# Transformer trunk: latent attention, gated delta-rule layer, convolutional feed-forward layers

A Trainium2 kernel in Tile, and a series of changes to it. Each change is traced through the code, then its result is given.

The trunk keeps the residual stream in four `h` tiles and runs an attention layer, a feed-forward layer, a gated delta-rule layer and a second feed-forward layer. Each weight chunk is loaded from DRAM and split into a high and a low float32r part, and `mm3` adds three matmuls per product in PSUM. In `gdn_layer` a list of weight steps in the sequence of `ORDER` is interleaved with generator tasks, which wait for each other's events and count `m` banks in `used["m"]`. For each block of four heads, `gdn_invert` inverts 32-wide triangular blocks on `nc.gpsimd`, `gdn_merge` joins them to 128-wide inverses in `ut` with matmuls, and `gdn_heads` applies them to `x`. The framework grants tile slots at first write and inserts the semaphores; within this layer the instructions are scheduled manually.

## The inputs

The reference program's inputs, by name, type and shape:

~~~text
x: float32 [1, 256, 2048]
positions: int32 [1, 256]
mla_norm: float32 [1, 2048]
mla_w_in: float32 [1, 2048, 1088]
mla_q_norm: float32 [1, 512]
mla_kv_norm: float32 [1, 512]
mla_w_uq: float32 [1, 512, 3072]
mla_w_ukv: float32 [1, 512, 4096]
mla_w_o: float32 [1, 2048, 2048]
gdn_norm: float32 [1, 2048]
gdn_w_in: float32 [1, 2048, 12352]
gdn_conv_w: float32 [1, 4, 8192]
gdn_a_log: float32 [1, 32]
gdn_dt_bias: float32 [1, 32]
gdn_out_norm: float32 [1, 128]
gdn_w_o: float32 [1, 4096, 2048]
ffn_norm: float32 [2, 2048]
ffn_w_up: float32 [2, 2048, 11264]
ffn_conv_w: float32 [2, 3, 11264]
ffn_conv_b: float32 [2, 11264]
ffn_w_down: float32 [2, 5632, 2048]
final_norm: float32 [2048]
~~~

## The kernel

This version passes the check below. Parts that the changes do not touch are left out, as marked.

~~~python
import math
import numpy as np
import concourse.bacc as _bacc
import concourse.bass as bass
import concourse.tile as tile
from concourse import mybir
from concourse.bass_utils import run_bass_kernel_spmd
F32 = mybir.dt.float32
F32R = mybir.dt.float32r
I32 = mybir.dt.int32
AF = mybir.ActivationFunctionType
ALU = mybir.AluOpType
E = mybir.EngineType
ENGINES = {E.PE, E.Activation, E.DVE, E.Pool, E.SP}
AX = mybir.AxisListType
PSUM = bass.MemoryType.PSUM
DRAM = bass.MemoryType.DRAM
P = 128
T = 256
D = 2048
KD = D // P
EPS = 1e-6
MLA_H = 16
RANK = 512
NOPE = 128
ROPE = 64
QK = NOPE + ROPE
THETA = 10000.0
QKH = 16
VH = 32
KEY = 2048
VAL = 4096
CONV_DIM = 2 * KEY + VAL
DFF = 5632
NFT = 2 * DFF // P
NEG = -3.0e38
WB = 4
ORDER = "q0 v0 q1 z0 v1 q2 z1 v2 q3 o0 z2 v3 o1 q4 z3 v4 o2 q5 z4 v5 q6 o3 z5 q7 v6 o4 z6 v7 o5 z7 o6 o7"
V_MLA = 0
V_GDN = V_MLA + 16
V_FFN = V_GDN + 16
V_FIN = V_FFN + 32
V_QN = V_FIN + 16
V_KVN = V_QN + 4
V_ON = V_KVN + 4
V_FCW = V_ON + 1
V_FCB = V_FCW + 2 * 3 * NFT
V_GCW = V_FCB + 2 * NFT
V_ALOG = V_GCW + 4 * (CONV_DIM // P)
V_DTB = V_ALOG + 1
NV = V_DTB + 1
C_ID = 0
C_TRI = 128
C_REST = 256
C_CMASK = 384
C_FREQ = 512
C_SIGN = 513
C_AB = 514
NCONST = 515
def shape_consts():
    c = np.zeros((P, NCONST), np.float32)
    i = np.arange(P)
    c[:, C_ID:C_ID + P] = np.eye(P)
    c[:, C_TRI:C_TRI + P] = i[:, None] <= i[None, :]
    c[:, C_REST:C_REST + P] = i[:, None] > i[None, :]
    c[:, C_CMASK:C_CMASK + P] = np.where(i[None, :] <= i[:, None], 0.0, NEG)
    f = THETA ** (-np.arange(0, ROPE, 2, dtype=np.float64) / ROPE)
    c[:, C_FREQ] = f.astype(np.float32)[i % 32]
    c[:, C_SIGN] = np.where((i // 32) % 2 == 0, -1.0, 1.0)
    c[:, C_AB] = np.where(i < 96, -1.0, 1.0)
    return c
def bc(ap, pos, n):
    a = ap.unsqueeze(pos)
    s = list(a.shape)
    s[pos] = n
    return a.broadcast_to(s)
class Flow:
    def __init__(self, trunk):
        self.t = trunk
        self.steps, self.tasks, self.events = [], [], set()
        self.now = 0
        self.used = {"acc": 0, "m": 0}
    def step(self, load, products, opens=False, needs=None):
        self.steps.append([load, products, opens, needs, None])
    def banks(self, n):
        while self.used["m"] + n > 4:
            yield 1
        self.used["m"] += n
    def release(self, n, of="m"):
        self.used[of] -= n
    def mark(self, *e):
        self.events.add(e)
    def until(self, *e):
        while e not in self.events:
            yield 1
    def spawn(self, gen, wait=1):
        self.tasks.append([self.now + wait, gen])
    def run_tasks(self):
        for task in list(self.tasks):
            if task[0] <= self.now:
                r = next(task[1], None)
                if r is None:
                    self.tasks.remove(task)
                else:
                    task[0] = self.now + r
# ... lines 106 to 125 left out
class Trunk:
    def __init__(self, tc, d, pools):
        self.tc, self.nc, self.d = tc, tc.nc, d
        self.cp, self.wp, self.hp, self.sp, self.acc, self.mp, self.dp = pools
        self.uid = 0
    def n(self, s):
        self.uid += 1
        return f"{s}_{self.uid}"
    def misc(self):
        return self.mp.tile([P, 512], F32, tag="m", name=self.n("m"))
    def setup(self):
        nc, cp = self.nc, self.cp
        self.const = cp.tile([P, NCONST], F32, name="const")
        self.vec = cp.tile([P, NV], F32, name="vec")
        self.h = [self.hp.tile([P, 4, T], F32, name=f"h{g}", tag=f"h{g}") for g in range(4)]
# ... lines 141 to 147 left out
        for nm, v in (("d", 1.0 / D), ("r", 1.0 / RANK)):
            t = cp.tile([P, P], F32, name=f"ones_{nm}")
# ... lines 150 to 152 left out
        for i, v in enumerate((EPS,)):
            t = cp.tile([P, 1], F32, name=f"eps{i}")
            nc.gpsimd.memset(t, v)
            self.eps[v] = t
        t = cp.tile([P, 1], F32, name="warm")
        nc.scalar.activation(t, self.eps[EPS], AF.Identity)
        self.x2 = [self.hp.tile([P, 4, 2, T], F32R, name=f"x2{g}", tag=f"x2{g}") for g in range(4)]
    def weights(self, src, shape, views=None, split=None):
        return self.split(self.load(src, shape), split or shape, views)
    def load(self, src, shape):
        raw = self.wp.tile([P] + shape, F32, tag="raw", name=self.n("raw"), bufs=5)
        for part, sv in (src if isinstance(src, list) else [(slice(None), src)]):
            self.nc.sync.dma_start(raw[:, :, part], sv)
        return raw
    def split(self, raw, shape, views=None):
        nc = self.nc
        wh = self.wp.tile([P] + shape, F32R, tag="wh", name=self.n("wh"), bufs=WB)
        wl = self.wp.tile([P] + shape, F32R, tag="wl", name=self.n("wl"), bufs=WB)
        for dst, of in views or ((lambda t: t, lambda t: t),):
            nc.scalar.activation(dst(wh), of(raw), AF.Copy)
            nc.vector.tensor_tensor(dst(wl), of(raw), dst(wh).bitcast(F32), ALU.subtract)
        return wh, wl
    def chunk(self, w, r0, c0, nk=2, cols=512, views=None):
        return self.weights(w[r0:r0 + nk * P, c0:c0 + cols].rearrange("(k p) m -> p k m", p=P), [nk, cols], views)
    def mm3(self, ps, ws, xs, start, stop):
        wh, wl = ws
        xh, xl = xs
        mm = self.nc.tensor.matmul
        mm(ps, wh, xh, start=start, stop=False, skip_group_check=True)
        mm(ps, wh, xl, start=False, stop=False, skip_group_check=True)
        mm(ps, wl, xh, start=False, stop=stop, skip_group_check=True)
    def banks(self):
        return [self.acc.tile([P, 512], F32, tag="acc", name=self.n("acc")) for _ in range(2)]
    def columns(self, ps, wt, k0, first, last, xs, nk=2):
        wh, wl = wt
        for k in range(nk):
            xh, xl = xs(k0 + k)
            for n in range(4):
                c = slice(n * P, n * P + P)
                self.mm3(ps[n // 2][:, (n % 2) * T:(n % 2) * T + T],
                         (wh[:, k, c], wl[:, k, c]), (xh, xl),
                         first and k == 0 and n % 2 == 0, last and k == nk - 1)
    def wide(self, w, r0, c0, nk, x2, ps=None, last=True):
        mm = self.nc.tensor.matmul
        first = ps is None
        if first:
            ps = [(self.acc if n % 2 else self.mp).tile([P, 512], F32, tag="acc" if n % 2 else "m",
# ... lines 200 to 210 left out
        return ps
    def x_of(self, k):
        x = self.x2[k // 4][:, k % 4]
        return x[:, 0, :], x[:, 1, :]
    def group_d(self, w, c0, before=None):
        ps = self.banks()
        self.rows(ps, w, 0, c0, KD, self.x_of, before=before)
        return ps
    def rows(self, ps, w, r0, c0, nk, xs, first=True, last=True, before=None):
        for k in range(0, nk, 2):
            if before:
                before(k)
            self.columns(ps, self.chunk(w, r0 + k * P, c0), k, first and k == 0, last and k == nk - 2, xs)
    def norm_begin(self):
        self.sq = self.sp.tile([P, T], F32, tag="sqacc", name=self.n("sqacc"))
    def split_scaled(self, hi, lo, src, w0, tiles):
        nc = self.nc
        for n in tiles:
            nc.scalar.activation(hi[:, n, :], src[:, n, :], AF.Identity, scale=self.vec[:, w0 + n:w0 + n + 1])
        for n in tiles:
            nc.vector.scalar_tensor_tensor(lo[:, n, :], src[:, n, :], self.vec[:, w0 + n:w0 + n + 1],
                                           hi[:, n, :].bitcast(F32), ALU.mult, ALU.subtract)
    def sumsq(self, dst, src, first):
        nc = self.nc
        s = self.sp.tile([P, 4, T], F32, tag="sq4", name=self.n("sq4"))
        nc.gpsimd.tensor_tensor(s, src, src, ALU.mult)
        nc.gpsimd.tensor_tensor(s[:, 0:2, :], s[:, 0:2, :], s[:, 2:4, :], ALU.add)
        if first:
            nc.gpsimd.tensor_tensor(dst, s[:, 0, :], s[:, 1, :], ALU.add)
        else:
            nc.gpsimd.tensor_tensor(s[:, 0, :], s[:, 0, :], s[:, 1, :], ALU.add)
            nc.gpsimd.tensor_tensor(dst, dst, s[:, 0, :], ALU.add)
    def norm_group(self, g, w0):
        self.split_scaled(self.x2[g][:, :, 0, :], self.x2[g][:, :, 1, :], self.h[g], w0 + 4 * g, range(4))
        self.sumsq(self.sq, self.h[g], g == 0)
    def rsqrt(self, dst, sq, ones, eps):
        n = sq.free_size()
        ps = self.misc()
        self.nc.tensor.matmul(ps[:, :n], self.ones[ones], sq, start=True, stop=True)
        self.nc.scalar.activation(dst, ps[:, :n], AF.Sqrt, bias=self.eps[eps])
        self.nc.vector.reciprocal(dst, dst)
    def norm_end(self):
        if self.sq is None:
            return
        self.rstd = self.sp.tile([P, T], F32, tag="rstd", name=self.n("rstd"), bufs=2)
        self.rsqrt(self.rstd, self.sq, "d", EPS)
        self.sq = None
    def residual(self, g, ps):
        for b in range(2):
            hv = self.h[g][:, 2 * b:2 * b + 2, :]
            self.nc.vector.tensor_tensor(hv, ps[b].rearrange("p (n t) -> p n t", t=T), hv, ALU.add)
    def rope_tables(self, pool):
        nc, c = self.nc, self.const
        pi = self.sp.tile([P, T], I32, tag="ropet", name="pos_i", bufs=2)
        nc.gpsimd.dma_start(pi, self.d["positions"].broadcast_to([P, T]))
        a = self.sp.tile([P, T], F32, tag="ropes", name="ang", bufs=2)
        k = self.sp.tile([P, T], F32, tag="ropet", name="angk", bufs=2)
# ... lines 268 to 281 left out
        self.cos = pool.tile([P, T], F32, name="cos")
        self.sin = pool.tile([P, T], F32, name="sin")
# ... lines 284 to 289 left out
    def rope(self, dst, x):
        nc = self.nc
        s = self.sp.tile([P, T], F32, tag="ropes", name=self.n("ropes"), bufs=2)
        t = self.sp.tile([P, T], F32, tag="ropet", name=self.n("ropet"), bufs=2)
        for a, b in ((0, 1), (1, 0), (2, 3), (3, 2)):
            nc.scalar.activation(s[32 * a:32 * a + 32, :], x[32 * b:32 * b + 32, :], AF.Copy)
        nc.vector.tensor_tensor(t, x, self.cos, ALU.mult)
        nc.gpsimd.tensor_tensor(s, s, self.sin, ALU.mult)
        nc.gpsimd.tensor_tensor(dst, t, s, ALU.add)
    def latent(self, ps, w0, nm):
        nc = self.nc
        c = self.mla.tile([P, 4, T], F32, tag="lat", name=f"lat_{nm}")
        hi = self.mla.tile([P, 4, T], F32R, name=f"lath_{nm}")
        lo = self.mla.tile([P, 4, T], F32R, name=f"latl_{nm}")
# ... lines 304 to 306 left out
        s = self.mla.tile([P, T], F32, tag="latsq", name=self.n("latsq"))
        self.sumsq(s, c, True)
        r = self.mla.tile([P, T], F32, tag="latr", name=self.n("latr"))
# ... lines 310 to 347 left out
    def attention(self, b):
# ... lines 349 to 354 left out
        s0 = self.mla.tile([P, 4, P], F32, tag="s0", name=f"s0_{b}")
        s1 = self.mla.tile([P, 4, T], F32, tag="s1", name=f"s1_{b}")
        def score(dst, hh, qs, ke):
            mm(dst, qn[:, hh, qs], kn[:, hh, 0:ke], start=True, stop=False)
            mm(dst, qr[:, hh // 2, qs], kr[:, hh % 2, 0:ke], start=False, stop=True)
# ... lines 360 to 370 left out
        st = self.mla.tile([P, 2, 4], F32, tag="smax", name=f"smax_{b}")
        z = self.mla.tile([P, 2, 4], F32, tag="ssum", name=f"ssum_{b}")
# ... lines 373 to 380 left out
        pt = self.mla.tile([P, 4, 3, P], F32, tag="pt", name=f"pt_{b}")
# ... lines 382 to 386 left out
        oh = self.mla.tile([P, 4, T], F32R, tag="oh", name=f"oh_{b}", bufs=2)
        ol = self.mla.tile([P, 4, T], F32R, tag="ol", name=f"ol_{b}", bufs=2)
# ... lines 389 to 399 left out
    def mla_out(self, b, o, final):
        for g in range(4):
            ps = self.banks()
            self.rows(ps, self.d["mla_w_o"], b * 512, g * 512, 4, o)
            self.residual(g, ps)
            if final is not None:
                self.norm_group(g, final)
    def mla_layer(self, pool):
# ... lines 408 to 410 left out
        def arrive(k):
            g, n = k // 4, k % 4
            self.load_x(g, n)
            self.split_scaled(self.x2[g][:, :, 0, :], self.x2[g][:, :, 1, :], self.h[g], V_MLA + 4 * g, range(n, n + 2))
            if n == 2:
                self.sumsq(self.sq, self.h[g], g == 0)
# ... lines 417 to 431 left out
        krx = pool.tile([P, T], F32, name="krx")
        krr = pool.tile([P, T], F32, name="krr")
        self.kr = pool.tile([P, 2, T], F32, name="kr")
# ... lines 435 to 439 left out
        for nm, shape in (("qn", [4, T]), ("qr", [2, T]), ("kn", [4, T]), ("v", [2, 4, P])):
            setattr(self, nm, [pool.tile([P] + shape, F32, name=f"{nm}{i}") for i in range(2)])
        def heads(b):
            for pr in range(2):
                self.mla_q(b, pr)
            for pr in range(2):
                self.mla_kv(b, pr)
# ... lines 447 to 456 left out
    def ffn_conv(self, layer, ps, tile0):
        nc = self.nc
        u = self.ffn.tile([P, 4, T + 2], F32, tag="u", name=self.n("u"), bufs=2)
        self.norm_end()
        c = self.ffn.tile([P, 4, T], F32, tag="conv", name=self.n("conv"), bufs=4)
# ... lines 462 to 473 left out
    def ffn_pair(self, layer, j):
        nc = self.nc
        w = self.d["ffn_w_up"][layer]
        x2 = lambda k: self.x2[k // 4][:, k % 4]
        g = self.ffn_conv(layer, self.wide(w, 0, j * 512, KD, x2), 4 * j)
        nc.scalar.activation(g, g, AF.Silu)
        u = self.ffn_conv(layer, self.wide(w, 0, DFF + j * 512, KD, x2), DFF // P + 4 * j)
        nc.vector.tensor_tensor(u, u, g, ALU.mult)
        a = self.ffn.tile([P, 4, 2, T], F32R, tag="a", name=self.n("a"), bufs=6)
        nc.scalar.activation(a[:, :, 0, :], u, AF.Copy)
        nc.vector.tensor_tensor(a[:, :, 1, :], u, a[:, :, 0, :].bitcast(F32), ALU.subtract)
        return a
# ... lines 486 to 497 left out
    def ffn_layer(self, layer, pool, final):
        self.ffn = pool
        self.ffn_down(layer, 0, [self.ffn_pair(layer, j) for j in range(5)], None)
        acts = [self.ffn_pair(layer, j) for j in range(5, 11)]
        self.norm_begin()
        self.ffn_down(layer, 5, acts, final)
    def gdn_norms(self, sq):
        nc = self.nc
        yield 4
        yield from self.f.banks(1)
        ps = self.misc()
        nc.tensor.matmul(ps[:, 0:T], self.ones["d"], sq, start=True, stop=True)
        for t in range(2):
            nc.tensor.matmul(ps[:, T + t:T + t + 1], sq[:, t * P:t * P + P], self.ones["d"][:, 0:1], start=True, stop=True)
        yield 1
        nc.scalar.activation(self.rstd, ps[:, 0:T], AF.Sqrt, bias=self.eps[EPS])
        nc.scalar.activation(self.rcol, ps[:, T:T + 2], AF.Sqrt, bias=self.eps[EPS])
        nc.vector.reciprocal(self.rstd, self.rstd)
        nc.vector.reciprocal(self.rcol, self.rcol)
        self.f.release(1)
        self.f.mark("rstd")
    def gdn_gates(self, ps):
        nc = self.nc
        yield from self.f.until("rstd")
        yield 1
        tl = lambda i: self.sp.tile([P, T], F32, tag=("ropes", "ropet")[i % 2], name=f"gate{i}", bufs=2)
        y, e, t, q = tl(0), tl(1), tl(2), tl(3)
        v, c = nc.vector, self.const
        v.tensor_tensor(y, ps[:, 0:T], self.rstd, ALU.mult)
        self.f.release(1)
        v.tensor_scalar(y, y, c[:, C_AB:C_AB + 1], self.vec[:, V_DTB:V_DTB + 1], ALU.mult, ALU.add)
        v.tensor_scalar(e, y, -1.0, None, ALU.mult)
        v.tensor_tensor(e, e, y, ALU.min)
        nc.scalar.activation(e, e, AF.Exp)
        al = self.g.tile([P, 1], F32, name="al")
        nc.scalar.activation(al, self.vec[:, V_ALOG:V_ALOG + 1], AF.Exp)
        yield 1
        v.tensor_scalar(t, e, 2.0, None, ALU.add)
        v.reciprocal(t, t)
        v.tensor_tensor(e, e, t, ALU.mult)
        v.tensor_tensor(t, e, e, ALU.mult)
        v.tensor_scalar(q, t, 2.0 / 17, 2.0 / 15, ALU.mult, ALU.add)
        for m in (13, 11, 9, 7, 5, 3, 1):
            if m in (13, 7):
                yield 1
            v.tensor_tensor(q, q, t, ALU.mult)
            v.tensor_scalar(q, q, 2.0 / m, None, ALU.add)
        yield 1
        v.tensor_tensor(q, q, e, ALU.mult)
        v.scalar_tensor_tensor(y, y, 0.0, q, ALU.max, ALU.add)
        v.tensor_scalar(y, y, al, -1.0, ALU.mult, ALU.mult)
        yield 3
        gt = self.g.tile([P, 2, 64], F32, name="gt")
        yield from self.f.banks(1)
        ps = self.misc()
        for b in range(2):
            nc.tensor.transpose(ps[:, b * P:b * P + P], y[:, b * P:b * P + P], self.ident)
        yield 1
        v.tensor_copy(gt, ps[:, 0:T].rearrange("p (b c) -> p b c", c=P)[:, :, 64:P])
        self.f.release(1)
        nc.scalar.activation(self.beta, gt[:, :, 0:VH], AF.Exp)
        yield 1
        yield from self.f.banks(1)
        ps = self.misc()
        row = self.sp.tile([VH, T], F32, tag="ropes", name="grow", bufs=2)
# ... lines 563 to 568 left out
        for b in range(2):
            v.tensor_scalar(self.cneg[:, 2 * b, :], ps[:, b * VH:b * VH + VH], -1.0, None, ALU.mult)
            v.tensor_tensor(self.cb[:, b, :], ps[:, b * VH:b * VH + VH], gt[:, b, 0:VH], ALU.add)
        v.tensor_copy(self.cneg[:, 1, :], ps[:, 64:64 + VH])
        nc.gpsimd.dma_start(self.grow, row)
        self.f.release(1)
        self.f.mark("gates")
    def gdn_conv(self, ps, tiles, dst):
        nc = self.nc
        yield from self.f.until("rstd")
        self.u_at = (self.u_at + 1) % 2
        u = self.us[self.u_at]
        for b in range(2):
            nc.vector.tensor_tensor(u[:, 2 * b:2 * b + 2, 3:], ps[b].rearrange("p (n t) -> p n t", t=T),
                                    bc(self.rstd, 1, 2), ALU.mult)
        self.f.release(2, "acc")
        yield 1
        for n in range(4):
            w = lambda i: self.vec[:, V_GCW + i * (CONV_DIM // P) + tiles[n]:][:, 0:1]
            nc.scalar.activation(dst[:, n, :], u[:, n, 3:T + 3], AF.Identity, scale=w(3))
            for i in (2, 1, 0):
                nc.vector.scalar_tensor_tensor(dst[:, n, :], u[:, n, i:T + i], w(i), dst[:, n, :], ALU.mult, ALU.add)
            yield 1
        yield 1
        nc.scalar.activation(dst, dst, AF.Silu)
        yield 1
    def gdn_decays(self, b):
        nc = self.nc
        hs = slice(4 * b, 4 * b + 4)
        at = self.g.tile([P, 4, 3, P], F32, tag="at", name=f"at_{b}", bufs=2)
        nl = self.g.tile([P, 4, 2, P], F32, tag="nl", name=f"nl_{b}", bufs=2)
        self.at[b], self.nl[b] = at, nl
        src = self.grow[hs, :].partition_broadcast(P)
        nc.sync.dma_start(at[:, :, 0:2, :].rearrange("p h c i -> p h (c i)"), src)
        nc.sync.dma_start(at[:, :, 2, :], src[:, :, P:T])
        nc.sync.dma_start(nl.rearrange("p h c i -> p h (c i)"), src)
        nc.gpsimd.tensor_tensor(at, at, bc(self.cneg[:, :, hs].rearrange("p c h -> p h c"), 3, P), ALU.add)
        for c in (0, 2):
            nc.gpsimd.affine_select(at[:, :, c, :], at[:, :, c, :], pattern=[[0, 4], [1, P]], base=0,
                                    channel_multiplier=-1, compare_op=ALU.is_ge, fill=-1.0e4)
        nc.gpsimd.tensor_tensor(nl, bc(self.cb[:, :, hs].rearrange("p c h -> p h c"), 3, P), nl, ALU.subtract)
        nc.gpsimd.affine_select(nl, nl, pattern=[[0, 4], [0, 2], [-1, P]], base=0,
                                channel_multiplier=1, compare_op=ALU.is_gt, fill=-1.0e4)
    def gdn_exps(self, b):
        self.nc.scalar.activation(self.at[b], self.at[b], AF.Exp)
        self.nc.scalar.activation(self.nl[b], self.nl[b], AF.Exp)
        self.f.mark("dec", b)
    def gdn_qk(self, b, ps):
        nc = self.nc
        mm = nc.tensor.matmul
        qk = self.g.tile([P, 4, T], F32, tag="qk", name=f"qk_{b}")
        yield from self.gdn_conv(ps, [2 * b, 2 * b + 1, QKH + 2 * b, QKH + 2 * b + 1], qk)
        yield from self.f.until("dec", b)
        at, nl = self.at[b], self.nl[b]
        hs4 = slice(4 * b, 4 * b + 4)
        p21 = self.g.tile([P, 4, P], F32, tag="p21", name=f"p21_{b}", bufs=2)
        sm = self.g.tile([P, 4, 2, 2], F32, tag="sm", name=f"sm_{b}", bufs=2)
        bk = self.g.tile([P, 2, 2, 4], F32, tag="bk", name=f"bk_{b}", bufs=2)
        dk, dq, rk2, rk = (sm[:, i].rearrange("p e c -> p (e c)") for i in range(4))
        self.p21[b], self.bk[b], self.eq[b] = p21, bk, sm[:, 1]
        def grams(e):
            q, k = qk[:, e, :], qk[:, 2 + e, :]
            kk, kq = self.misc(), self.misc()
            for ps, m in ((kk, k), (kq, q)):
                mm(ps[:, 0:T], k[:, 0:P], m, start=True, stop=True)
                mm(ps[:, T:T + P], k[:, P:T], m[:, P:T], start=True, stop=True)
            for c, ps in enumerate((kk, kq)):
                mm(ps[:, 3 * P:4 * P], q[:, c * P:c * P + P], q[:, c * P:c * P + P], start=True, stop=True)
            return kk, kq
        def norms(e, kk, kq):
            hs, es = slice(2 * e, 2 * e + 2), slice(2 * e, 2 * e + 2)
            junk = self.g.tile([P, P], F32, tag="junk", name=f"junk_{b}_{e}")
            for dst, ps, c in ((dk[:, 2 * e:], kk, 0), (dk[:, 2 * e + 1:], kk, 2), (dq[:, 2 * e:], kk, 3),
                               (dq[:, 2 * e + 1:], kq, 3)):
                nc.vector.scalar_tensor_tensor(junk, ps[:, c * P:c * P + P], 1.0, self.ident, ALU.mult, ALU.mult,
                                               accum_out=dst[:, 0:1])
            nc.vector.tensor_scalar(rk2[:, es], dk[:, es], -1.0, -1e-6, ALU.mult, ALU.add)
            nc.vector.reciprocal(rk2[:, es], rk2[:, es])
            for c in range(2):
                nc.vector.scalar_tensor_tensor(nl[:, hs, c, :], bc(kk[:, 2 * c * P:2 * c * P + P], 1, 2),
                                               rk2[:, 2 * e + c:2 * e + c + 1], nl[:, hs, c, :], ALU.mult, ALU.mult)
        def weigh(e, kk, kq):
            hs = slice(2 * e, 2 * e + 2)
            nc.vector.tensor_tensor(p21[:, hs, :], bc(kk[:, P:2 * P], 1, 2), at[:, hs, 1, :], ALU.mult)
            nc.vector.tensor_tensor(at[:, hs].rearrange("p h c i -> p h (c i)"), bc(kq[:, 0:3 * P], 1, 2),
                                    at[:, hs].rearrange("p h c i -> p h (c i)"), ALU.mult)
        yield from self.f.banks(2)
        ps = grams(0)
        yield 1
        norms(0, *ps)
        weigh(0, *ps)
        self.f.release(2)
        yield from self.f.banks(2)
        ps = grams(1)
        yield 1
        norms(1, *ps)
        nc.scalar.activation(rk, rk2, AF.Sqrt, scale=-1.0)
        self.f.mark("sys", b)
        weigh(1, *ps)
        self.f.release(2)
        yield 1
        for i, r in ((0, 3), (1, 2)):
            nc.vector.tensor_tensor(bk[:, i].rearrange("p c (e h) -> p c e h", h=2),
                                    self.beta[:, :, hs4].rearrange("p c (e h) -> p c e h", h=2),
                                    bc(sm[:, r].rearrange("p e c -> p c e"), 3, 2), ALU.mult)
        nc.vector.tensor_scalar(dq, dq, 128 * EPS, 128 * EPS * 1e-6, ALU.mult, ALU.add)
        self.f.mark("kk", b)
    def gdn_decay_line(self):
        yield from self.f.until("gates")
        for b in range(VH // 4):
            if b > 1:
                yield from self.f.until("o", b - 2)
                yield 1
            self.gdn_decays(b)
            self.decays_done += 1
            yield 5
            self.gdn_exps(b)
    def gdn_inverse_line(self):
        for b in range(VH // 4):
            yield from self.f.until("sys", b)
            yield 1
            yield from self.gdn_invert(b)
            yield 2
            self.f.mark("inv", b)
    def gdn_invert(self, b):
        nc = self.nc
        e = nc.gpsimd
        nl = self.nl[b]
        n = self.decays_done
        dr = [self.dp.tile([4, 8, 32, 32], F32, tag=f"inv{i}", name=f"inv{i}_{b}", bufs=2) for i in range(2)]
        t = self.g.tile([32, 32, 32], F32, tag="ti", name=f"ti_{b}")
        tmp = self.g.tile([32, 256], F32, tag="tmp", name=f"tmp_{b}")
        for a in range(4):
            s = slice(32 * a, 32 * a + 32)
            nc.sync.dma_start(dr[0][a].rearrange("s i j -> i s j"), nl[s, :, :, s].rearrange("p h c j -> p (h c) j"))
        nc.sync.dma_start(t, dr[0].rearrange("a s i j -> (a s) i j"))
        e.memset(t.rearrange("p i j -> p (i j)")[:, 0:1024:33], 1.0)
        for i in range(1, 31):
            m = 31 - i
            tv = tmp[:, 0:m * i].rearrange("p (r c) -> p r c", c=i)
            e.tensor_tensor(tv, t[:, i + 1:, i:i + 1].broadcast_to([32, m, i]),
                            t[:, i:i + 1, 0:i].broadcast_to([32, m, i]), ALU.mult)
            e.tensor_tensor(t[:, i + 1:, 0:i], t[:, i + 1:, 0:i], tv, ALU.add)
            if i in (8, 16):
                yield 6
        e.dma_start(dr[1].rearrange("a s i j -> (a s) i j"), t)
        yield 6 + 3 * (self.decays_done - n)
        if b:
            yield from self.f.until("merge", b - 1)
        for a in range(4):
            nc.sync.dma_start(self.tl[32 * a:32 * a + 32, :, 32 * (a % 2):32 * (a % 2) + 32], dr[1][a].rearrange("s i j -> i s j"))
    def gdn_merge(self, b):
        nc = self.nc
        mm = nc.tensor.matmul
        ut, tl = self.ut, self.tl
        nl = self.nl[b].rearrange("p h c j -> p (h c) j")
        quad = [slice(32 * a, 32 * a + 32) for a in range(4)]
        for a, c in enumerate(quad):
            nc.vector.transpose(ut[c, :, c], tl[c, :, quad[a % 2]])
        yield 1
        y = self.g.tile([P, 8, 64], F32, tag="y", name=f"y_{b}")
        yield from self.f.banks(1)
        p1 = self.misc()
        for lo in (0, 64):
            a, c = slice(lo, lo + 32), slice(lo + 32, lo + 64)
            for s in range(8):
                mm(p1[a, s * 32:s * 32 + 32], nl[c, s, a], ut[c, s, c], start=True, stop=True)
        yield 1
        for lo in (0, 64):
            a = slice(lo, lo + 32)
            nc.vector.tensor_copy(y[a, :, 0:32], p1[a, 0:256].rearrange("p (s j) -> p s j", j=32))
        self.f.release(1)
        yield 1
        yield from self.f.banks(1)
        p2 = self.misc()
        for lo in (0, 64):
            a = slice(lo, lo + 32)
            for s in range(8):
                mm(p2[a, s * 32:s * 32 + 32], tl[a, s, 0:32], y[a, s, 0:32], start=True, stop=True)
        yield 1
        for lo in (0, 64):
            a, c = slice(lo, lo + 32), slice(lo + 32, lo + 64)
            nc.vector.tensor_copy(ut[a, :, c], p2[a, 0:256].rearrange("p (s j) -> p s j", j=32))
        self.f.release(1)
        nc.vector.transpose(tl[quad[1], :, quad[0]], ut[quad[0], :, quad[1]])
        yield 1
        yield from self.f.banks(1)
        p4 = self.misc()
        lo, hi = slice(0, 64), slice(64, P)
        v = lambda ps: ps[lo, :].rearrange("p (s j) -> p s j", j=64)
        for s in range(8):
            mm(v(p4)[:, s, :], nl[hi, s, lo], ut[hi, s, hi], start=True, stop=True)
        yield 1
        nc.vector.tensor_copy(y[lo], v(p4))
        self.f.release(1)
        yield 1
        yield from self.f.banks(1)
        p5 = self.misc()
        for s in range(8):
            mm(v(p5)[:, s, :], tl[lo, s, :], y[lo, s, :], start=True, stop=True)
        self.f.mark("merge", b)
        yield 1
        nc.vector.tensor_copy(ut[lo, :, hi], v(p5))
        self.f.release(1)
        yield 1
    def gdn_heads(self, b):
        nc = self.nc
        mm = nc.tensor.matmul
        f = self.f
        yield from f.until("inv", b)
        yield 1
        yield from self.gdn_merge(b)
        yield from f.until("x", b)
        yield 1
        x, at = self.x[b], self.at[b]
        hv = lambda ps: ps.rearrange("p (h c) -> p h c", c=P)
        def solve(t):
            ps = self.misc()
            for h in range(4):
                mm(hv(ps)[:, h, :], self.ut[:, 2 * h + t, :], x[:, t, h, :], start=True, stop=True)
            return ps
        yield from f.banks(1)
        ps = solve(0)
        yield 1
        nc.scalar.activation(x[:, 0], hv(ps), AF.Copy)
        f.release(1)
        yield 1
        yield from f.banks(1)
        ps = self.misc()
        for h in range(4):
            mm(hv(ps)[:, h, :], self.p21[b][:, h, :], x[:, 0, h, :], start=True, stop=True)
        yield 1
        t = self.g.tile([P, 4, P], F32, tag="x1", name=f"x1_{b}")
        nc.vector.tensor_tensor(t, hv(ps), bc(self.bk[b][:, 1, 1, :], 2, P), ALU.mult)
        f.release(1)
        nc.vector.tensor_tensor(x[:, 1], x[:, 1], t, ALU.add)
        yield 1
        yield from f.banks(1)
        ps = solve(1)
        yield 1
        nc.scalar.activation(x[:, 1], hv(ps), AF.Copy)
        f.release(1)
        while self.z_end[b] > f.now + 3:
            yield 1
        yield 1
        s = self.g.tile([P, 2, 4], F32, tag="os", name=f"os_{b}")
        r = self.g.tile([P, 2, 4], F32, tag="or", name=f"or_{b}")
        yield from f.banks(2)
        pss = [self.misc() for _ in range(2)]
        for t in range(2):
            for h in range(4):
# ... lines 820 to 825 left out
        junk = self.g.tile([P, P], F32, tag="osq", name=f"osq_{b}")
# ... lines 827 to 830 left out
        for t in range(2):
            nc.vector.scalar_tensor_tensor(r[:, t, :].rearrange("p (e h) -> p e h", h=2),
                                           s[:, t, :].rearrange("p (e h) -> p e h", h=2), 1.0 / 128,
                                           bc(self.eq[b][:, :, t], 2, 2), ALU.mult, ALU.add)
        nc.scalar.activation(r, r, AF.Sqrt)
        yield 1
        nc.vector.reciprocal(r, r)
        yield from f.until("z", b)
        z = self.z[b]
        for t in range(2):
            for h in range(4):
                nc.vector.scalar_tensor_tensor(z[:, t, h, :], pss[t][:, h * P:h * P + P], r[:, t, h:h + 1], z[:, t, h, :],
                                               ALU.mult, ALU.mult)
            f.release(1)
            if t == 0:
                yield 1
        yield 1
        oh = self.g.tile([P, 4, T], F32R, tag="oh", name=f"gh_{b}", bufs=2)
        ol = self.g.tile([P, 4, T], F32R, tag="ol", name=f"gl_{b}", bufs=2)
# ... lines 850 to 865 left out
    def gdn_v(self, b, ps):
        nc = self.nc
        f = self.f
        vt = self.g.tile([P, 4, T], F32, tag="vt", name=f"vt_{b}")
        yield from self.gdn_conv(ps, [2 * QKH + 4 * b + n for n in range(4)], vt)
        yield from f.until("kk", b)
        if b:
            yield from f.until("o", b - 1)
        x = self.g.tile([P, 2, 4, P], F32, tag="x", name=f"x_{b}")
        self.x[b] = x
        for t in range(2):
            yield from f.banks(1)
            ps = self.misc()
            for n in range(4):
                nc.tensor.transpose(ps[:, n * P:n * P + P], vt[:, n, t * P:t * P + P], self.ident)
            yield 1
            nc.vector.tensor_tensor(x[:, t], ps.rearrange("p (n c) -> p n c", c=P),
                                    bc(self.bk[b][:, 0, t, :], 2, P), ALU.mult)
            f.release(1)
        f.mark("x", b)
    def gdn_z(self, b, ps):
        if b:
            yield from self.f.until("y", b - 1)
        z = self.g.tile([P, 2, 4, P], F32, tag="z", name=f"z_{b}")
        for t in range(2):
            self.nc.scalar.activation(z[:, t].rearrange("p h c -> p (h c)"), ps[t], AF.Silu, scale=self.rcol[:, t:t + 1])
        self.z[b] = z
        self.f.release(2, "acc")
        self.f.mark("z", b)
        return
        yield
    def gdn_residual(self, g, ps, final):
        self.residual(g, ps)
        self.f.release(2, "acc")
        if final is not None:
            if g == 0:
                self.norm_begin()
            self.norm_group(g, final)
        return
        yield
    def gdn_layer(self, pool):
        nc = self.nc
        mm = nc.tensor.matmul
        self.g = pool
        self.decays_done = 0
        self.us = [pool.tile([P, 4, T + 3], F32, name=f"us{i}") for i in range(2)]
        self.u_at = 0
        for u in self.us:
            nc.gpsimd.memset(u[:, :, 0:3], 0.0)
        self.ut = pool.tile([P, 8, P], F32, name="ut")
        self.tl = pool.tile([P, 8, 64], F32, name="tl")
        for t in (self.ut, self.tl):
            nc.gpsimd.memset(t, 0.0)
        self.rcol = pool.tile([P, 2], F32, name="rcol")
        self.beta = pool.tile([P, 2, VH], F32, name="beta")
        self.cneg = pool.tile([P, 3, VH], F32, name="cneg")
        self.cb = pool.tile([P, 2, VH], F32, name="cb")
        self.grow = self.dp.tile([VH, T], F32, name="grow_dram")
        self.rstd = self.sp.tile([P, T], F32, tag="rstd", name="rstd_gdn", bufs=2)
        nb = VH // 4
        for nm in ("at", "nl", "p21", "bk", "eq", "x", "z", "go", "z_end"):
            setattr(self, nm, {})
        f = self.f = Flow(self)
        sq, self.sq = self.sq, None
        w_in, w_o = self.d["gdn_w_in"], self.d["gdn_w_o"]
        rows = lambda w, r, n, c0, c: w[r * P:r * P + n * P, c0:c0 + c].rearrange("(k p) m -> p k m", p=P)
        def products(n, k, xs, start, stop):
            def go(wh, wl):
                if start:
                    n["ps"] = self.banks()
                self.columns(n["ps"], (wh, wl), k, start, stop, xs)
                if stop:
                    f.spawn(n["end"](n["ps"]))
            return go
        def qk(b):
            n = {"end": lambda ps: self.gdn_qk(b, ps)}
            for k in range(0, KD, 2):
                def load(k=k):
                    r = rows(w_in, k, 2, 0, 2 * KEY)
                    return self.load([(slice(i * 256, i * 256 + 256), r[:, :, i * KEY + b * 256:i * KEY + b * 256 + 256])
                                      for i in range(2)], [2, 512])
                f.step(load, products(n, k, self.x_of, k == 0, k == KD - 2), k == 0)
                if b == 0 and k >= KD - 6 and k < KD - 2:
                    gates((k - KD + 6) * 4)
        gate = {}
        def gates(k0):
            def go(wh, wl):
                if k0 == 0:
                    f.used["m"] += 1
                    gate["ps"] = self.misc()
                for k in range(8):
                    self.mm3(gate["ps"][:, 0:T], (wh[:, k, :], wl[:, k, :]), self.x_of(k0 + k), k0 + k == 0, k0 + k == KD - 1)
                if k0:
                    f.spawn(self.gdn_gates(gate["ps"]))
            f.step(lambda: self.load(rows(w_in, k0, 8, CONV_DIM + VAL - 64, P), [8, P]), go)
        def v(b):
            n = {"end": lambda ps: self.gdn_v(b, ps)}
            for k in range(0, KD, 2):
                f.step(lambda k=k: self.load(rows(w_in, k, 2, 2 * KEY + b * 512, 512), [2, 512]),
                       products(n, k, self.x_of, k == 0, k == KD - 2), k == 0)
        def z(b):
            n = {}
            for k in range(0, KD, 2):
                def go(wh, wl, k=k):
                    if k == 0:
                        n["ps"] = self.banks()
                    ps = n["ps"]
                    for kk in range(2):
                        xh, xl = self.x_of(k + kk)
                        for t in range(2):
                            s = slice(t * P, t * P + P)
                            mm(ps[t], xh[:, s], wh[:, kk, :], start=k + kk == 0, stop=False)
                            mm(ps[t], xh[:, s], wl[:, kk, :], start=False, stop=False)
                            mm(ps[t], xl[:, s], wh[:, kk, :], start=False, stop=k + kk == KD - 1)
                    if k == KD - 2:
                        f.spawn(self.gdn_z(b, ps))
                f.step(lambda k=k: self.load(rows(w_in, k, 2, CONV_DIM + b * 512, 512), [2, 512]), go, k == 0)
            self.z_end[b] = len(f.steps)
        def out(b):
            xs = lambda k: (self.go[b][0][:, k, :], self.go[b][1][:, k, :])
            for g in range(4):
                n = {"end": lambda ps, g=g: self.gdn_residual(g, ps, V_FFN + 16 if b == nb - 1 else None)}
                for k in (0, 2):
                    def go(wh, wl, k=k, n=n):
                        products(n, k, xs, k == 0, k == 2)(wh, wl)
                    f.step(lambda k=k, g=g: self.load(rows(w_o, 4 * b + k, 2, g * 512, 512), [2, 512]), go, k == 0, ("y", b))
        for part in ORDER.split():
            {"q": qk, "v": v, "z": z, "o": out}[part[0]](int(part[1]))
        f.spawn(self.gdn_norms(sq), 0)
# ... lines 995 to 999 left out
    def final_group(self, g):
        nc = self.nc
        if g == 0:
            self.y = [self.hp.tile([P, 4, T], F32, name=f"y{i}", tag=f"x2{i}") for i in range(4)]
            self.last_sq = self.sp.tile([P, 4, T], F32, tag="sq4", name="last_sq")
            self.r_last = self.sp.tile([P, 2], F32, tag="rlast", name="rlast")
            self.tc.keep_in_program_order(nc.scalar.activation(self.r_last[:, 0:1], self.eps[EPS], AF.Sqrt))
        if g < 3:
            self.sumsq(self.sq, self.h[g], g == 0)
            for n in range(4):
                c = V_FIN + 4 * g + n
                nc.scalar.activation(self.y[g][:, n, :], self.h[g][:, n, :], AF.Identity, scale=self.vec[:, c:c + 1])
        else:
            for n in (0, 2):
                nc.scalar.activation(self.last_sq[:, n:n + 2, :], self.h[g][:, n:n + 2, :], AF.Square)
    def finish(self):
# ... lines 1016 to 1028 left out
        rc = self.sp.tile([P, T], F32, tag="rstd", name="rstd_last", bufs=2)
# ... lines 1030 to 1045 left out
    def store(self, n, src):
        r = n * P
        self.nc.sync.dma_start(self.d["out"][r:r + src.shape[1] * P, :].rearrange("(c p) t -> p c t", p=P), src)
def body(tc, d):
    from contextlib import ExitStack
    with ExitStack() as es:
        pool = lambda name, bufs=1, **kw: es.enter_context(tc.tile_pool(name=name, bufs=bufs, **kw))
# ... lines 1053 to 1056 left out
        with tc.tile_pool(name="mla", bufs=1) as mp:
            t.mla_layer(mp)
        with tc.tile_pool(name="ffn0", bufs=1) as fp:
            t.ffn_layer(0, fp, lambda g: t.norm_group(g, V_GDN))
        with tc.tile_pool(name="gdn", bufs=1) as gp:
            with tc.manual_schedule(engines=ENGINES):
                t.gdn_layer(gp)
        with tc.tile_pool(name="ffn1", bufs=1) as fp:
# ... lines 1065 to 1084 left out
def kernel(**inputs):
    ins = layout(inputs)
    nc = _bacc.Bacc("TRN2", target_bir_lowering=False, num_devices=1)
    d = {k: nc.dram_tensor(f"in_{k}_dram", v.shape, mybir.dt.from_np(v.dtype), kind="ExternalInput").ap()
         for k, v in ins.items()}
    d["out"] = nc.dram_tensor("out_0_dram", (D, T), F32, kind="ExternalOutput").ap()
    with tile.TileContext(nc, schedule_with_timeline_sim=True) as tc:
        body(tc, d)
    r = run_bass_kernel_spmd(nc, [{f"in_{k}_dram": v for k, v in ins.items()}], core_ids=[0])
    return np.ascontiguousarray(r.results[0]["out_0_dram"].T)[None]
~~~

## The check

Each version is built for the chip and then run in the instruction-level simulator with its race detector on. The run must end, and the outputs must be finite and agree with the reference within bounds. A version can fail by a data race (a PSUM bank conflict among them), a semaphore race, a deadlock, NaN or inf, wrong values, a read of memory that it has not written, or a refusal by the build. The simulator fills memory that was never written with NaN and refuses most reads of bytes that still belong to an earlier tile. Tile gives a tile its slot at its first write; tiles of one tag take their slots in the order in which the code first writes them, while other ready work may be reordered; a deadlock over slots is found when the kernel is built.

## Change 1, to the kernel above

~~~diff
--- before.py
+++ after.py
@@ -36,6 +36,7 @@
 NEG = -3.0e38
 WB = 4
 ORDER = "q0 v0 q1 z0 v1 q2 z1 v2 q3 o0 z2 v3 o1 q4 z3 v4 o2 q5 z4 v5 q6 o3 z5 q7 v6 o4 z6 v7 o5 z7 o6 o7"
+IL = 18
 V_MLA = 0
 V_GDN = V_MLA + 16
 V_FFN = V_GDN + 16
@@ -546,7 +547,7 @@
         v.tensor_tensor(q, q, e, ALU.mult)
         v.scalar_tensor_tensor(y, y, 0.0, q, ALU.max, ALU.add)
         v.tensor_scalar(y, y, al, -1.0, ALU.mult, ALU.mult)
-        yield 3
+        yield 1
         gt = self.g.tile([P, 2, 64], F32, name="gt")
         yield from self.f.banks(1)
         ps = self.misc()
@@ -589,7 +590,6 @@
             for i in (2, 1, 0):
                 nc.vector.scalar_tensor_tensor(dst[:, n, :], u[:, n, i:T + i], w(i), dst[:, n, :], ALU.mult, ALU.add)
             yield 1
-        yield 1
         nc.scalar.activation(dst, dst, AF.Silu)
         yield 1
     def gdn_decays(self, b):
@@ -642,7 +642,7 @@
                                (dq[:, 2 * e + 1:], kq, 3)):
                 nc.vector.scalar_tensor_tensor(junk, ps[:, c * P:c * P + P], 1.0, self.ident, ALU.mult, ALU.mult,
                                                accum_out=dst[:, 0:1])
-            nc.vector.tensor_scalar(rk2[:, es], dk[:, es], -1.0, -1e-6, ALU.mult, ALU.add)
+            nc.vector.tensor_scalar(rk2[:, es], dk[:, es], 1e-6, None, ALU.add)
             nc.vector.reciprocal(rk2[:, es], rk2[:, es])
             for c in range(2):
                 nc.vector.scalar_tensor_tensor(nl[:, hs, c, :], bc(kk[:, 2 * c * P:2 * c * P + P], 1, 2),
@@ -662,7 +662,7 @@
         ps = grams(1)
         yield 1
         norms(1, *ps)
-        nc.scalar.activation(rk, rk2, AF.Sqrt, scale=-1.0)
+        nc.scalar.activation(rk, rk2, AF.Sqrt)
         self.f.mark("sys", b)
         weigh(1, *ps)
         self.f.release(2)
@@ -680,7 +680,6 @@
                 yield from self.f.until("o", b - 2)
                 yield 1
             self.gdn_decays(b)
-            self.decays_done += 1
             yield 5
             self.gdn_exps(b)
     def gdn_inverse_line(self):
@@ -688,20 +687,19 @@
             yield from self.f.until("sys", b)
             yield 1
             yield from self.gdn_invert(b)
-            yield 2
             self.f.mark("inv", b)
     def gdn_invert(self, b):
         nc = self.nc
         e = nc.gpsimd
         nl = self.nl[b]
-        n = self.decays_done
         dr = [self.dp.tile([4, 8, 32, 32], F32, tag=f"inv{i}", name=f"inv{i}_{b}", bufs=2) for i in range(2)]
+        for a in range(4):
+            s = slice(32 * a, 32 * a + 32)
+            e.dma_start(dr[0][a].rearrange("s i j -> i s j"), nl[s, :, :, s].rearrange("p h c j -> p (h c) j"))
         t = self.g.tile([32, 32, 32], F32, tag="ti", name=f"ti_{b}")
         tmp = self.g.tile([32, 256], F32, tag="tmp", name=f"tmp_{b}")
-        for a in range(4):
-            s = slice(32 * a, 32 * a + 32)
-            nc.sync.dma_start(dr[0][a].rearrange("s i j -> i s j"), nl[s, :, :, s].rearrange("p h c j -> p (h c) j"))
-        nc.sync.dma_start(t, dr[0].rearrange("a s i j -> (a s) i j"))
+        e.dma_start(t, dr[0].rearrange("a s i j -> (a s) i j"))
+        e.tensor_scalar(t, t, -1.0, None, ALU.mult)
         e.memset(t.rearrange("p i j -> p (i j)")[:, 0:1024:33], 1.0)
         for i in range(1, 31):
             m = 31 - i
@@ -710,13 +708,13 @@
                             t[:, i:i + 1, 0:i].broadcast_to([32, m, i]), ALU.mult)
             e.tensor_tensor(t[:, i + 1:, 0:i], t[:, i + 1:, 0:i], tv, ALU.add)
             if i in (8, 16):
-                yield 6
+                yield IL // 3
         e.dma_start(dr[1].rearrange("a s i j -> (a s) i j"), t)
-        yield 6 + 3 * (self.decays_done - n)
+        yield IL // 3 - 1
         if b:
             yield from self.f.until("merge", b - 1)
         for a in range(4):
-            nc.sync.dma_start(self.tl[32 * a:32 * a + 32, :, 32 * (a % 2):32 * (a % 2) + 32], dr[1][a].rearrange("s i j -> i s j"))
+            e.dma_start(self.tl[32 * a:32 * a + 32, :, 32 * (a % 2):32 * (a % 2) + 32], dr[1][a].rearrange("s i j -> i s j"))
     def gdn_merge(self, b):
         nc = self.nc
         mm = nc.tensor.matmul
@@ -736,7 +734,7 @@
         yield 1
         for lo in (0, 64):
             a = slice(lo, lo + 32)
-            nc.vector.tensor_copy(y[a, :, 0:32], p1[a, 0:256].rearrange("p (s j) -> p s j", j=32))
+            nc.vector.tensor_scalar(y[a, :, 0:32], p1[a, 0:256].rearrange("p (s j) -> p s j", j=32), -1.0, None, ALU.mult)
         self.f.release(1)
         yield 1
         yield from self.f.banks(1)
@@ -759,7 +757,7 @@
         for s in range(8):
             mm(v(p4)[:, s, :], nl[hi, s, lo], ut[hi, s, hi], start=True, stop=True)
         yield 1
-        nc.vector.tensor_copy(y[lo], v(p4))
+        nc.vector.tensor_scalar(y[lo], v(p4), -1.0, None, ALU.mult)
         self.f.release(1)
         yield 1
         yield from self.f.banks(1)
@@ -791,29 +789,23 @@
         ps = solve(0)
         yield 1
         nc.scalar.activation(x[:, 0], hv(ps), AF.Copy)
-        f.release(1)
-        yield 1
-        yield from f.banks(1)
+        yield 1
         ps = self.misc()
         for h in range(4):
             mm(hv(ps)[:, h, :], self.p21[b][:, h, :], x[:, 0, h, :], start=True, stop=True)
         yield 1
         t = self.g.tile([P, 4, P], F32, tag="x1", name=f"x1_{b}")
         nc.vector.tensor_tensor(t, hv(ps), bc(self.bk[b][:, 1, 1, :], 2, P), ALU.mult)
-        f.release(1)
-        nc.vector.tensor_tensor(x[:, 1], x[:, 1], t, ALU.add)
-        yield 1
-        yield from f.banks(1)
+        nc.vector.tensor_tensor(x[:, 1], x[:, 1], t, ALU.subtract)
+        yield 1
         ps = solve(1)
         yield 1
         nc.scalar.activation(x[:, 1], hv(ps), AF.Copy)
-        f.release(1)
         while self.z_end[b] > f.now + 3:
             yield 1
         yield 1
         s = self.g.tile([P, 2, 4], F32, tag="os", name=f"os_{b}")
         r = self.g.tile([P, 2, 4], F32, tag="or", name=f"or_{b}")
-        yield from f.banks(2)
         pss = [self.misc() for _ in range(2)]
         for t in range(2):
             for h in range(4):
@@ -907,7 +899,6 @@
         nc = self.nc
         mm = nc.tensor.matmul
         self.g = pool
-        self.decays_done = 0
         self.us = [pool.tile([P, 4, T + 3], F32, name=f"us{i}") for i in range(2)]
         self.u_at = 0
         for u in self.us:
~~~

The change makes `rk2` positive, moves the negations to `t`, `y` and the `x[:, 1]` update, issues the inversion's DMAs from `nc.gpsimd`, shortens several yields, and drops some bank calls in `gdn_heads`. Two things are to be checked: whether every consumer of `nl` and `bk` applies the sign that `rk2` now carries, and whether `used["m"]` in `gdn_heads` stays equal to the `m` banks still awaiting reads.

The lines for `rk2` now give +1/(dk + 1e-6), so `nl` holds +A, where the inverse of I + A is wanted. `gdn_invert` adds products of its input N and so inverts I − N; `e.tensor_scalar(t, t, -1.0, None, ALU.mult)` makes N = −A. `gdn_merge` needs −T22·A21·T11, and `p1` and `p4`, its two products with `nl`, are each negated once into `y`. `bk[:, 1]` carries positive `rk2`, and its update became `ALU.subtract`. `rk` is the root of a positive number. Every printed consumer is flipped once.

`f.banks(1)` adds 1 before `solve(0)`, and three tiles follow, each read before the next. The `pss` pair adds nothing yet releases 2, so `used["m"]` loses 1 per block and is not the live count. It only paces issue: a slot is granted after its old tile's reads. Once `gdn_heads` runs, of the printed users only `pss` waits for later matmuls, those of `z`, and it holds 2 of 4 slots. Tiles of `grams` and `gdn_v` are read one yield after their matmuls, so no circle closes.

Verdict: it passes the check.

Result: the version passed the check.

## Change 2, on top of change 1

~~~diff
--- before.py
+++ after.py
@@ -35,7 +35,7 @@
 NFT = 2 * DFF // P
 NEG = -3.0e38
 WB = 4
-ORDER = "q0 v0 q1 z0 v1 q2 z1 v2 q3 o0 z2 v3 o1 q4 z3 v4 o2 q5 z4 v5 q6 o3 z5 q7 v6 o4 z6 v7 o5 z7 o6 o7"
+ORDER = "q0 v0 q1 z0 v1 q2 z1 v2 q3 o0 z2 v3 o1 q4 z3 v4 o2 q5 z4 v5 o3 q6 z5 v6 q7 o4 z6 v7 o5 z7 o6 o7"
 IL = 18
 V_MLA = 0
 V_GDN = V_MLA + 16
@@ -789,23 +789,29 @@
         ps = solve(0)
         yield 1
         nc.scalar.activation(x[:, 0], hv(ps), AF.Copy)
-        yield 1
+        f.release(1)
+        yield 1
+        yield from f.banks(1)
         ps = self.misc()
         for h in range(4):
             mm(hv(ps)[:, h, :], self.p21[b][:, h, :], x[:, 0, h, :], start=True, stop=True)
         yield 1
         t = self.g.tile([P, 4, P], F32, tag="x1", name=f"x1_{b}")
         nc.vector.tensor_tensor(t, hv(ps), bc(self.bk[b][:, 1, 1, :], 2, P), ALU.mult)
+        f.release(1)
         nc.vector.tensor_tensor(x[:, 1], x[:, 1], t, ALU.subtract)
         yield 1
+        yield from f.banks(1)
         ps = solve(1)
         yield 1
         nc.scalar.activation(x[:, 1], hv(ps), AF.Copy)
+        f.release(1)
         while self.z_end[b] > f.now + 3:
             yield 1
         yield 1
         s = self.g.tile([P, 2, 4], F32, tag="os", name=f"os_{b}")
         r = self.g.tile([P, 2, 4], F32, tag="or", name=f"or_{b}")
+        yield from f.banks(2)
         pss = [self.misc() for _ in range(2)]
         for t in range(2):
             for h in range(4):
~~~

The change reorders the later parts of `ORDER` and puts back the `f.release` and `f.banks` calls between the stages of `gdn_heads`. Two things are to be checked: whether every bank counted into `used["m"]` by `gdn_heads` is released exactly once after its last read is issued, and whether `qk`, `vt` and `us` are free of pending readers when `v6` and `q7` write them in the new order.

The counter in `gdn_heads` goes +1 before `solve(0)` and −1 after the copy into `x[:, 0]`, +1 and −1 around the `p21` product and its read into `t`, and +1 and −1 around `solve(1)` and its copy. `f.banks(2)` then adds 2, and the `pss` loop runs `f.release(1)` twice, each time after that tile's four multiplies into `z`. The sum is 0 per block, and each release stands behind the last printed read.

`self.u_at = (self.u_at + 1) % 2` alternates, and `q` and `v` parts now alternate throughout `ORDER`, so `q` parts use `us[1]` and `v` parts `us[0]`. A convolution issues its last read of `u` four yields after writing it; `q6` and `q7` end 24 steps apart, `v5` and `v6` 32. The readers of `qk_6` and `vt_5` hang on event `o` of block 4. `o3` carries `("y", 3)`, and 32 steps run from its first to `v6`'s last, 40 to `q7`'s, against 17 printed yields in `gdn_heads` from `inv` to `pss`. `inv` of 4 itself takes 26 printed yields from `o` of 2, and `o2`'s first step stands 32 before `o3`'s. The framework also holds each write behind the earlier reads.

Verdict: it passes the check.

Result: the version passed the check.

## Change 3, to the kernel above

~~~diff
--- before.py
+++ after.py
@@ -736,7 +736,7 @@
         yield 1
         for lo in (0, 64):
             a = slice(lo, lo + 32)
-            nc.vector.tensor_copy(y[a, :, 0:32], p1[a, 0:256].rearrange("p (s j) -> p s j", j=32))
+            nc.vector.tensor_scalar(y[a, :, 0:32], p1[a, 0:256].rearrange("p (s j) -> p s j", j=32), -1.0, None, ALU.mult)
         self.f.release(1)
         yield 1
         yield from self.f.banks(1)
@@ -759,7 +759,7 @@
         for s in range(8):
             mm(v(p4)[:, s, :], nl[hi, s, lo], ut[hi, s, hi], start=True, stop=True)
         yield 1
-        nc.vector.tensor_copy(y[lo], v(p4))
+        nc.vector.tensor_scalar(y[lo], v(p4), -1.0, None, ALU.mult)
         self.f.release(1)
         yield 1
         yield from self.f.banks(1)
~~~

The change replaces the two `tensor_copy` evacuations of `p1` and `p4` into `y` in `gdn_merge` with multiplications by -1.0. Two things are to be checked: whether the sign that `norms` gives `nl` makes the negated `y` yield the off-diagonal blocks of the inverse in `ut`, and whether both `tensor_scalar` reads cover the elements the matmuls wrote and precede the banks' reuse.

`rk2` is still the reciprocal of `dk` times -1.0 plus -1e-6, hence −1/(dk + 1e-6), and `norms` multiplies it into `nl`. So `nl` holds N = −A. `gdn_invert` sets the diagonal to 1.0 and adds products of N, which gives the 32-wide blocks of the inverse of I − N. The block below the diagonal of that inverse is T21 = T22·N21·T11, with a plus. `p1` holds the transpose of T22·N21, and `p2` multiplies it by T11 transposed. With -1.0 applied on the way into `y`, `ut[a, :, c]` receives −T21. The `p4` stage flips again, with 64-wide factors that are already wrong.

The reads themselves are complete: `p1[a, 0:256]` covers the 8 × 32 columns written on partitions 0 to 31 and 64 to 95, `v(p4)` covers 8 × 64 columns on 64 partitions, and both precede `self.f.release(1)`. Only the sign breaks. `solve` uses `self.ut` as its stationary operand, so all tokens after the first 32 of a 128-token chunk mix earlier ones with wrong weights, and finite but wrong numbers reach the output.

Verdict: it gives wrong values.

Result: the version gave wrong values.

~~~text
output 0 (1, 256, 2048): relative error 7.044e-02 (under 2e-2 is asked for); farthest at (0, 164, 1471): 5.751173496246338 for 1.0011464357376099
~~~

## Change 4, to the kernel above

~~~diff
--- before.py
+++ after.py
@@ -546,7 +546,7 @@
         v.tensor_tensor(q, q, e, ALU.mult)
         v.scalar_tensor_tensor(y, y, 0.0, q, ALU.max, ALU.add)
         v.tensor_scalar(y, y, al, -1.0, ALU.mult, ALU.mult)
-        yield 3
+        yield 1
         gt = self.g.tile([P, 2, 64], F32, name="gt")
         yield from self.f.banks(1)
         ps = self.misc()
@@ -589,7 +589,6 @@
             for i in (2, 1, 0):
                 nc.vector.scalar_tensor_tensor(dst[:, n, :], u[:, n, i:T + i], w(i), dst[:, n, :], ALU.mult, ALU.add)
             yield 1
-        yield 1
         nc.scalar.activation(dst, dst, AF.Silu)
         yield 1
     def gdn_decays(self, b):
@@ -642,7 +641,7 @@
                                (dq[:, 2 * e + 1:], kq, 3)):
                 nc.vector.scalar_tensor_tensor(junk, ps[:, c * P:c * P + P], 1.0, self.ident, ALU.mult, ALU.mult,
                                                accum_out=dst[:, 0:1])
-            nc.vector.tensor_scalar(rk2[:, es], dk[:, es], -1.0, -1e-6, ALU.mult, ALU.add)
+            nc.vector.tensor_scalar(rk2[:, es], dk[:, es], 1e-6, None, ALU.add)
             nc.vector.reciprocal(rk2[:, es], rk2[:, es])
             for c in range(2):
                 nc.vector.scalar_tensor_tensor(nl[:, hs, c, :], bc(kk[:, 2 * c * P:2 * c * P + P], 1, 2),
@@ -662,7 +661,7 @@
         ps = grams(1)
         yield 1
         norms(1, *ps)
-        nc.scalar.activation(rk, rk2, AF.Sqrt, scale=-1.0)
+        nc.scalar.activation(rk, rk2, AF.Sqrt)
         self.f.mark("sys", b)
         weigh(1, *ps)
         self.f.release(2)
@@ -680,7 +679,6 @@
                 yield from self.f.until("o", b - 2)
                 yield 1
             self.gdn_decays(b)
-            self.decays_done += 1
             yield 5
             self.gdn_exps(b)
     def gdn_inverse_line(self):
~~~

The change computes `rk2` as a positive reciprocal, drops the -1.0 scale from the square root for `rk`, removes the `decays_done` increment, and shortens yields in `gdn_gates` and `gdn_conv`. Two things are to be checked: whether `gdn_invert`, `gdn_merge` and the `x[:, 1]` update take the sign that `nl` and `bk` now carry, and whether the altered yields keep each engine's issue order free of circular waits.

`nc.vector.tensor_scalar(rk2[:, es], dk[:, es], 1e-6, None, ALU.add)` and the reciprocal give +1/(dk + 1e-6), so `norms` leaves +A in `nl`. `gdn_invert` copies this into `t` with no negation and adds `t[:, i + 1:, i:i + 1]` times `t[:, i:i + 1, 0:i]`, a recursion that inverts I − N from N. With N = +A it yields the inverse of I − A, where I + A is wanted: the first entry below the diagonal is +A instead of −A. `gdn_merge` copies `p1` and `p4` unchanged, so `ut` is that wrong inverse throughout. `bk[:, 1]` is beta times `rk2` and now positive, yet `nc.vector.tensor_tensor(x[:, 1], x[:, 1], t, ALU.add)` still adds, so the second chunk gains the term that it should lose.

The yields only move issue by a step or two; the transposes of `y` and the `Silu` on `dst` are ordered by data. `decays_done` stays 0, so the pause in `gdn_invert` is 6 + 3 · 0 = 6, and no event loses its mark. The run ends, with wrong numbers in the output through `x`.

Verdict: it gives wrong values.

Result: the version gave wrong values.

~~~text
output 0 (1, 256, 2048): relative error 2.736e-01 (under 2e-2 is asked for); farthest at (0, 80, 1624): 4.341076374053955 for 14.963252067565918
~~~

## Change 5, to the kernel above

~~~diff
--- before.py
+++ after.py
@@ -36,6 +36,7 @@
 NEG = -3.0e38
 WB = 4
 ORDER = "q0 v0 q1 z0 v1 q2 z1 v2 q3 o0 z2 v3 o1 q4 z3 v4 o2 q5 z4 v5 q6 o3 z5 q7 v6 o4 z6 v7 o5 z7 o6 o7"
+IL = 18
 V_MLA = 0
 V_GDN = V_MLA + 16
 V_FFN = V_GDN + 16
@@ -642,7 +643,7 @@
                                (dq[:, 2 * e + 1:], kq, 3)):
                 nc.vector.scalar_tensor_tensor(junk, ps[:, c * P:c * P + P], 1.0, self.ident, ALU.mult, ALU.mult,
                                                accum_out=dst[:, 0:1])
-            nc.vector.tensor_scalar(rk2[:, es], dk[:, es], -1.0, -1e-6, ALU.mult, ALU.add)
+            nc.vector.tensor_scalar(rk2[:, es], dk[:, es], 1e-6, None, ALU.add)
             nc.vector.reciprocal(rk2[:, es], rk2[:, es])
             for c in range(2):
                 nc.vector.scalar_tensor_tensor(nl[:, hs, c, :], bc(kk[:, 2 * c * P:2 * c * P + P], 1, 2),
@@ -662,7 +663,7 @@
         ps = grams(1)
         yield 1
         norms(1, *ps)
-        nc.scalar.activation(rk, rk2, AF.Sqrt, scale=-1.0)
+        nc.scalar.activation(rk, rk2, AF.Sqrt)
         self.f.mark("sys", b)
         weigh(1, *ps)
         self.f.release(2)
@@ -680,7 +681,6 @@
                 yield from self.f.until("o", b - 2)
                 yield 1
             self.gdn_decays(b)
-            self.decays_done += 1
             yield 5
             self.gdn_exps(b)
     def gdn_inverse_line(self):
@@ -688,7 +688,6 @@
             yield from self.f.until("sys", b)
             yield 1
             yield from self.gdn_invert(b)
-            yield 2
             self.f.mark("inv", b)
     def gdn_invert(self, b):
         nc = self.nc
@@ -716,7 +715,7 @@
         if b:
             yield from self.f.until("merge", b - 1)
         for a in range(4):
-            nc.sync.dma_start(self.tl[32 * a:32 * a + 32, :, 32 * (a % 2):32 * (a % 2) + 32], dr[1][a].rearrange("s i j -> i s j"))
+            e.dma_start(self.tl[32 * a:32 * a + 32, :, 32 * (a % 2):32 * (a % 2) + 32], dr[1][a].rearrange("s i j -> i s j"))
     def gdn_merge(self, b):
         nc = self.nc
         mm = nc.tensor.matmul
@@ -736,7 +735,7 @@
         yield 1
         for lo in (0, 64):
             a = slice(lo, lo + 32)
-            nc.vector.tensor_copy(y[a, :, 0:32], p1[a, 0:256].rearrange("p (s j) -> p s j", j=32))
+            nc.vector.tensor_scalar(y[a, :, 0:32], p1[a, 0:256].rearrange("p (s j) -> p s j", j=32), -1.0, None, ALU.mult)
         self.f.release(1)
         yield 1
         yield from self.f.banks(1)
@@ -759,7 +758,7 @@
         for s in range(8):
             mm(v(p4)[:, s, :], nl[hi, s, lo], ut[hi, s, hi], start=True, stop=True)
         yield 1
-        nc.vector.tensor_copy(y[lo], v(p4))
+        nc.vector.tensor_scalar(y[lo], v(p4), -1.0, None, ALU.mult)
         self.f.release(1)
         yield 1
         yield from self.f.banks(1)
~~~

The change makes `rk2` positive, negates both evacuations into `y`, issues the `tl` DMAs from `nc.gpsimd`, and removes the `decays_done` increment and a yield. Two things are to be checked: whether `t` in `gdn_invert` and the `x[:, 1]` update receive the sign their formulas assume, and whether the `tl` DMAs land after `dr[1]` is written and before `gdn_merge` reads `tl`.

`rk2` is now +1/(dk + 1e-6), so `nl` holds +A, and the two negations into `y` suit that: the merged block is −T22·A21·T11. The factors T11 and T22 come from `gdn_invert`, where `t` is loaded from `dr[0]` without a sign change and products are added, the recursion that inverts I − N from N. With N = +A each 32-wide block is the inverse of I − A, although I + A is wanted, so the merged blocks are wrong as well. A second fault follows in `gdn_heads`: `bk[:, 1]` is positive, but the update of `x[:, 1]` still uses `ALU.add`. The inverse is met first, since `solve(0)` applies `ut` before that update.

The `tl` DMAs are sound. The write of `dr[1]` is issued first; the Trainium skill's page on DMA bandwidth and descriptors says that a shared queue does not order two DMAs, and the framework supplies the completion wait. `inv` is marked after the `tl` DMAs are issued, and `gdn_heads` awaits `inv` before `gdn_merge` reads `tl`. The wrong inverse therefore reaches the output intact.

Verdict: it gives wrong values.

Result: the version gave wrong values.

~~~text
output 0 (1, 256, 2048): relative error 3.509e-01 (under 2e-2 is asked for); farthest at (0, 173, 1748): 14.02448844909668 for -3.429381847381592
~~~

## Change 6, on top of change 2

~~~diff
--- before.py
+++ after.py
@@ -35,7 +35,7 @@
 NFT = 2 * DFF // P
 NEG = -3.0e38
 WB = 4
-ORDER = "q0 v0 q1 z0 v1 q2 z1 v2 q3 o0 z2 v3 o1 q4 z3 v4 o2 q5 z4 v5 o3 q6 z5 v6 q7 o4 z6 v7 o5 z7 o6 o7"
+ORDER = "q0 v0 q1 z0 v1 q2 z1 v2 o0 q3 z2 v3 o1 q4 z3 v4 o2 q5 z4 v5 o3 q6 z5 v6 o4 q7 z6 v7 o5 z7 o6 o7"
 IL = 18
 V_MLA = 0
 V_GDN = V_MLA + 16
@@ -685,6 +685,8 @@
     def gdn_inverse_line(self):
         for b in range(VH // 4):
             yield from self.f.until("sys", b)
+            if b:
+                yield from self.f.until("merge", b - 1)
             yield 1
             yield from self.gdn_invert(b)
             self.f.mark("inv", b)
@@ -711,8 +713,6 @@
                 yield IL // 3
         e.dma_start(dr[1].rearrange("a s i j -> (a s) i j"), t)
         yield IL // 3 - 1
-        if b:
-            yield from self.f.until("merge", b - 1)
         for a in range(4):
             e.dma_start(self.tl[32 * a:32 * a + 32, :, 32 * (a % 2):32 * (a % 2) + 32], dr[1][a].rearrange("s i j -> i s j"))
     def gdn_merge(self, b):
@@ -894,7 +894,6 @@
         yield
     def gdn_residual(self, g, ps, final):
         self.residual(g, ps)
-        self.f.release(2, "acc")
         if final is not None:
             if g == 0:
                 self.norm_begin()
@@ -941,14 +940,13 @@
                     r = rows(w_in, k, 2, 0, 2 * KEY)
                     return self.load([(slice(i * 256, i * 256 + 256), r[:, :, i * KEY + b * 256:i * KEY + b * 256 + 256])
                                       for i in range(2)], [2, 512])
-                f.step(load, products(n, k, self.x_of, k == 0, k == KD - 2), k == 0)
+                f.step(load, products(n, k, self.x_of, k == 0, k == KD - 2))
                 if b == 0 and k >= KD - 6 and k < KD - 2:
                     gates((k - KD + 6) * 4)
         gate = {}
         def gates(k0):
             def go(wh, wl):
                 if k0 == 0:
-                    f.used["m"] += 1
                     gate["ps"] = self.misc()
                 for k in range(8):
                     self.mm3(gate["ps"][:, 0:T], (wh[:, k, :], wl[:, k, :]), self.x_of(k0 + k), k0 + k == 0, k0 + k == KD - 1)
@@ -959,7 +957,7 @@
             n = {"end": lambda ps: self.gdn_v(b, ps)}
             for k in range(0, KD, 2):
                 f.step(lambda k=k: self.load(rows(w_in, k, 2, 2 * KEY + b * 512, 512), [2, 512]),
-                       products(n, k, self.x_of, k == 0, k == KD - 2), k == 0)
+                       products(n, k, self.x_of, k == 0, k == KD - 2))
         def z(b):
             n = {}
             for k in range(0, KD, 2):
@@ -976,7 +974,7 @@
                             mm(ps[t], xl[:, s], wh[:, kk, :], start=False, stop=k + kk == KD - 1)
                     if k == KD - 2:
                         f.spawn(self.gdn_z(b, ps))
-                f.step(lambda k=k: self.load(rows(w_in, k, 2, CONV_DIM + b * 512, 512), [2, 512]), go, k == 0)
+                f.step(lambda k=k: self.load(rows(w_in, k, 2, CONV_DIM + b * 512, 512), [2, 512]), go)
             self.z_end[b] = len(f.steps)
         def out(b):
             xs = lambda k: (self.go[b][0][:, k, :], self.go[b][1][:, k, :])
@@ -985,7 +983,7 @@
                 for k in (0, 2):
                     def go(wh, wl, k=k, n=n):
                         products(n, k, xs, k == 0, k == 2)(wh, wl)
-                    f.step(lambda k=k, g=g: self.load(rows(w_o, 4 * b + k, 2, g * 512, 512), [2, 512]), go, k == 0, ("y", b))
+                    f.step(lambda k=k, g=g: self.load(rows(w_o, 4 * b + k, 2, g * 512, 512), [2, 512]), go, needs=("y", b))
         for part in ORDER.split():
             {"q": qk, "v": v, "z": z, "o": out}[part[0]](int(part[1]))
         f.spawn(self.gdn_norms(sq), 0)
~~~

The change reorders `ORDER`, moves the `merge` wait into `gdn_inverse_line`, and removes the steps' `opens` flags, the residual's `acc` release and the gate's `used["m"]` increment. Two things are to be checked: whether each `acc` tile's reads are issued before its slot's next tile is written, and whether `used["m"]` still bounds live `m` banks given the `f.release(1)` in `gdn_gates`.

`self.banks()` takes two `acc` tiles per group. With `rstd` marked, `gdn_conv` reads them one step after the last product, as does `gdn_residual`; only `gdn_z` waits longer, for `y` of b - 1. In the new `ORDER` every `z` from `z1` to `z6` is followed by `v` of b + 1 and then `o` of b - 1, and `z7` directly by `o6`. Those `o` steps carry `needs=("y", b)`, the very event that `gdn_z` awaits. So at most two pairs, four banks, are taken before the reads of `z` can issue, and those reads need no later matmul.

`gates` takes one `m` tile uncounted and `gdn_gates` releases 1, so from then on `used["m"]` is one below the live tiles, and `banks` admits five to four slots. The fifth's first matmul waits for a slot. `pss`, which waits for the matmuls of `z`, holds 2; tiles of `grams`, `gdn_merge`, the solves and `gdn_v` are read one yield after their matmuls. While the gate tile lives, before the grams of `q0`, `gdn_norms` holds at most one more. Each wait ends.

Verdict: it passes the check.

Result: the version passed the check.
